# Rescheduling of the activation-form sums, highs and lows in the merge phase's fast products

A Trainium2 kernel in raw Bass, reviewed for correctness before it was run.

## The reference

~~~python
import jax, jax.numpy as jnp
from jax import lax
import numpy as np
D_MODEL = 2048
BATCH = 1
SEQ = 256
DEPTH = 1
CHUNK = 64
Q_BLOCK = 128
N_MEM = 256
EPS = 1e-6
MLA_HEADS = 16
Q_LORA_RANK = 512
KV_LORA_RANK = 512
QK_NOPE_DIM = 128
QK_ROPE_DIM = 64
V_HEAD_DIM = 128
ROPE_BASE = 10000.0
MLA_WIDTH = MLA_HEADS * V_HEAD_DIM
MLSTM_HEADS = 8
MLSTM_QK_DIM = 128
MLSTM_V_DIM = 256
MLSTM_CONV = 4
MLSTM_QK_WIDTH = MLSTM_HEADS * MLSTM_QK_DIM
MLSTM_V_WIDTH = MLSTM_HEADS * MLSTM_V_DIM
CROSS_HEADS = 4
CROSS_HEAD_DIM = 128
CROSS_WIDTH = CROSS_HEADS * CROSS_HEAD_DIM
D_FF = 5632
FFN_CONV = 3
IN_SPLITS = (Q_LORA_RANK, KV_LORA_RANK, QK_ROPE_DIM,
             MLSTM_QK_WIDTH, MLSTM_QK_WIDTH, MLSTM_V_WIDTH, MLSTM_HEADS, MLSTM_HEADS, MLSTM_V_WIDTH,
             D_MODEL, D_MODEL)
IN_WIDTH = (Q_LORA_RANK + KV_LORA_RANK + QK_ROPE_DIM + 2 * MLSTM_QK_WIDTH + MLSTM_V_WIDTH
            + 2 * MLSTM_HEADS + MLSTM_V_WIDTH + 2 * D_MODEL)
kernel_name = "hybrid_mla_mlstm_gated_streaming_layer"
def rms_norm(x, g):
    xf = x.astype(jnp.float32)
    y = xf * lax.rsqrt(jnp.mean(xf * xf, axis=-1, keepdims=True) + EPS)
    return (y * g.astype(jnp.float32)).astype(x.dtype)
def causal_dwconv(x, w):
    k_width, s = w.shape[0], x.shape[1]
    xp = jnp.pad(x, ((0, 0), (k_width - 1, 0), (0, 0)))
    return sum(xp[:, j:j + s] * w[j] for j in range(k_width))
def rope_tables(positions):
    inv_freq = ROPE_BASE ** (-jnp.arange(0, QK_ROPE_DIM, 2, dtype=jnp.float32) / QK_ROPE_DIM)
    ang = positions.astype(jnp.float32)[..., None] * inv_freq
    return jnp.cos(ang), jnp.sin(ang)
def apply_rope(x, cos, sin):
    half = x.shape[-1] // 2
    x1, x2 = x[..., :half], x[..., half:]
    return jnp.concatenate([x1 * cos - x2 * sin, x2 * cos + x1 * sin], axis=-1).astype(x.dtype)
def mla_attention(z_qa, z_kv, z_kpe, cos, sin, g_qa, w_qb, g_kva, w_kvb,
                  g_qn_nope, g_qn_pe, g_kn_nope, g_kn_pe):
    b, s, _ = z_qa.shape
    q = (rms_norm(z_qa, g_qa) @ w_qb).reshape(b, s, MLA_HEADS, QK_NOPE_DIM + QK_ROPE_DIM)
    kv = (rms_norm(z_kv, g_kva) @ w_kvb).reshape(b, s, MLA_HEADS, QK_NOPE_DIM + V_HEAD_DIM)
    q_nope = rms_norm(q[..., :QK_NOPE_DIM], g_qn_nope)
    q_pe = apply_rope(rms_norm(q[..., QK_NOPE_DIM:], g_qn_pe), cos[:, :, None], sin[:, :, None])
    k_nope = rms_norm(kv[..., :QK_NOPE_DIM], g_kn_nope)
    v = kv[..., QK_NOPE_DIM:]
    k_pe = apply_rope(rms_norm(z_kpe, g_kn_pe), cos, sin)
    scale = (QK_NOPE_DIM + QK_ROPE_DIM) ** -0.5
    outs = []
    for j in range(s // Q_BLOCK):
        q0, q1 = j * Q_BLOCK, (j + 1) * Q_BLOCK
        k_end = q1
        sc = (jnp.einsum('bqhd,bkhd->bhqk', q_nope[:, q0:q1], k_nope[:, :k_end])
              + jnp.einsum('bqhr,bkr->bhqk', q_pe[:, q0:q1], k_pe[:, :k_end])).astype(jnp.float32) * scale
        q_chunk = (q0 + jnp.arange(Q_BLOCK)) // CHUNK
        k_chunk = jnp.arange(k_end) // CHUNK
        sc = jnp.where(k_chunk[None, :] <= q_chunk[:, None], sc, -jnp.inf)
        p = jax.nn.softmax(sc, axis=-1).astype(v.dtype)
        outs.append(jnp.einsum('bhqk,bkhd->bqhd', p, v[:, :k_end]))
    return jnp.concatenate(outs, axis=1).reshape(b, s, MLA_WIDTH)
def mlstm(zq, zk, zv, zi, zf, zo, conv_qk, b_if, g_hnorm):
    b, s, _ = zq.shape
    h_, dk, dv, l_ = MLSTM_HEADS, MLSTM_QK_DIM, MLSTM_V_DIM, CHUNK
    nc = s // l_
    qk = jax.nn.silu(causal_dwconv(jnp.concatenate([zq, zk], axis=-1), conv_qk))
    def to_chunks(t, d):
        return t.astype(jnp.float32).reshape(b, nc, l_, h_, d).transpose(1, 0, 3, 2, 4)
    q = to_chunks(qk[..., :MLSTM_QK_WIDTH], dk) * (dk ** -0.5)
    k = to_chunks(qk[..., MLSTM_QK_WIDTH:], dk)
    v = to_chunks(zv, dv)
    gates = (jnp.concatenate([zi, zf], axis=-1) + b_if).astype(jnp.float32)
    def gate_chunks(t):
        return t.reshape(b, nc, l_, h_).transpose(1, 0, 3, 2)
    log_i = gate_chunks(gates[..., :h_])
    bcum = jnp.cumsum(gate_chunks(jax.nn.log_sigmoid(gates[..., h_:])), axis=-1)
    causal = jnp.tril(jnp.ones((l_, l_), dtype=bool))
    def step(carry, inp):
        c_mat, n_vec, m = carry
        qc, kc, vc, bc, ic = inp
        logw = jnp.where(causal, bc[..., :, None] - bc[..., None, :] + ic[..., None, :], -jnp.inf)
        inter = bc + m[..., None]
        m_t = jnp.maximum(inter, jnp.max(logw, axis=-1))
        w_intra = jnp.exp(logw - m_t[..., None])
        w_inter = jnp.exp(inter - m_t)
        sc = jnp.einsum('bhtd,bhsd->bhts', qc, kc) * w_intra
        num = w_inter[..., None] * jnp.einsum('bhtd,bhde->bhte', qc, c_mat) + jnp.einsum('bhts,bhse->bhte', sc, vc)
        den = w_inter * jnp.einsum('bhtd,bhd->bht', qc, n_vec) + jnp.sum(sc, axis=-1)
        h = num / jnp.maximum(jnp.abs(den), jnp.exp(-m_t))[..., None]
        b_last = bc[..., -1]
        logu = b_last[..., None] - bc + ic
        m_new = jnp.maximum(b_last + m, jnp.max(logu, axis=-1))
        decay = jnp.exp(b_last + m - m_new)
        u = jnp.exp(logu - m_new[..., None])
        c_mat = decay[..., None, None] * c_mat + jnp.einsum('bhs,bhsd,bhse->bhde', u, kc, vc)
        n_vec = decay[..., None] * n_vec + jnp.einsum('bhs,bhsd->bhd', u, kc)
        return (c_mat, n_vec, m_new), h
    init = (jnp.zeros((b, h_, dk, dv), jnp.float32), jnp.zeros((b, h_, dk), jnp.float32),
            jnp.zeros((b, h_), jnp.float32))
    _, h = lax.scan(step, init, (q, k, v, bcum, log_i))
    h = h.transpose(1, 0, 3, 2, 4).reshape(b, s, h_, dv)
    h = rms_norm(h, g_hnorm).reshape(b, s, MLSTM_V_WIDTH).astype(zq.dtype)
    return h * jax.nn.sigmoid(zo)
def cross_attend(u, mm, wq_c, wk_c, wv_c, g_cq, g_ck, wo_c):
    b, s, _ = u.shape
    n_mem = mm.shape[1]
    q = rms_norm((u @ wq_c).reshape(b, s, CROSS_HEADS, CROSS_HEAD_DIM), g_cq)
    k = rms_norm((mm @ wk_c).reshape(b, n_mem, CROSS_HEADS, CROSS_HEAD_DIM), g_ck)
    v = (mm @ wv_c).reshape(b, n_mem, CROSS_HEADS, CROSS_HEAD_DIM)
    sc = jnp.einsum('bqhd,bkhd->bhqk', q, k).astype(jnp.float32) * (CROSS_HEAD_DIM ** -0.5)
    p = jax.nn.softmax(sc, axis=-1).astype(v.dtype)
    o = jnp.einsum('bhqk,bkhd->bqhd', p, v).reshape(b, s, CROSS_WIDTH)
    return o @ wo_c
def conv_glu_ffn(u, w_up, conv_ffn, b_conv_ffn, w_down):
    h = causal_dwconv(u @ w_up, conv_ffn) + b_conv_ffn
    return (jax.nn.silu(h[..., :D_FF]) * h[..., D_FF:]) @ w_down
def hybrid_layer(x, mem, cos, sin, g_mix, w_in, g_qa, w_qb, g_kva, w_kvb, g_qn_nope, g_qn_pe,
                 g_kn_nope, g_kn_pe, conv_qk, b_if, g_hnorm, p_a, p_b, w_out, g_cross, g_mem,
                 wq_c, wk_c, wv_c, g_cq, g_ck, wo_c, g_ffn, w_up, conv_ffn, b_conv_ffn, w_down):
    split_points = [int(p) for p in np.cumsum(IN_SPLITS)[:-1]]
    z = rms_norm(x, g_mix) @ w_in
    z_qa, z_kv, z_kpe, zq, zk, zv, zi, zf, zo, gate_a, gate_b = jnp.split(z, split_points, axis=-1)
    y_a = mla_attention(z_qa, z_kv, z_kpe, cos, sin, g_qa, w_qb, g_kva, w_kvb,
                        g_qn_nope, g_qn_pe, g_kn_nope, g_kn_pe)
    y_b = mlstm(zq, zk, zv, zi, zf, zo, conv_qk, b_if, g_hnorm)
    merged = jax.nn.sigmoid(gate_a) * (y_a @ p_a) + jax.nn.sigmoid(gate_b) * (y_b @ p_b)
    x = x + merged @ w_out
    x = x + cross_attend(rms_norm(x, g_cross), rms_norm(mem, g_mem), wq_c, wk_c, wv_c, g_cq, g_ck, wo_c)
    x = x + conv_glu_ffn(rms_norm(x, g_ffn), w_up, conv_ffn, b_conv_ffn, w_down)
    return x
def setup_inputs(seed: int = 0) -> dict:
    key = jax.random.key(seed)
    ks = iter(jax.random.split(key, 64))
    f32 = jnp.float32
    def w(shape, fan_in):
        return jax.random.normal(next(ks), (DEPTH,) + shape, f32) * (fan_in ** -0.5)
    def gain(shape):
        return 1.0 + 0.05 * jax.random.normal(next(ks), (DEPTH,) + shape, f32)
    x = jax.random.normal(next(ks), (BATCH, SEQ, D_MODEL), f32)
    mem = jax.random.normal(next(ks), (BATCH, N_MEM, D_MODEL), f32)
    offset = jax.random.randint(next(ks), (BATCH, 1), 0, 4096, dtype=jnp.int32)
    positions = (offset + jnp.arange(SEQ, dtype=jnp.int32)[None, :]).astype(jnp.int32)
    b_i = 0.1 * jax.random.normal(next(ks), (DEPTH, MLSTM_HEADS), f32)
    b_f = jnp.linspace(3.0, 6.0, MLSTM_HEADS, dtype=f32)[None, :] + 0.1 * jax.random.normal(next(ks), (DEPTH, MLSTM_HEADS), f32)
    return {
        "x": x,
        "mem": mem,
        "positions": positions,
        "g_mix": gain((D_MODEL,)),
        "w_in": w((D_MODEL, IN_WIDTH), D_MODEL),
        "g_qa": gain((Q_LORA_RANK,)),
        "w_qb": w((Q_LORA_RANK, MLA_HEADS * (QK_NOPE_DIM + QK_ROPE_DIM)), Q_LORA_RANK),
        "g_kva": gain((KV_LORA_RANK,)),
        "w_kvb": w((KV_LORA_RANK, MLA_HEADS * (QK_NOPE_DIM + V_HEAD_DIM)), KV_LORA_RANK),
        "g_qn_nope": gain((QK_NOPE_DIM,)),
        "g_qn_pe": gain((QK_ROPE_DIM,)),
        "g_kn_nope": gain((QK_NOPE_DIM,)),
        "g_kn_pe": gain((QK_ROPE_DIM,)),
        "conv_qk": w((MLSTM_CONV, 2 * MLSTM_QK_WIDTH), MLSTM_CONV),
        "b_if": jnp.concatenate([b_i, b_f], axis=-1),
        "g_hnorm": gain((MLSTM_HEADS, MLSTM_V_DIM)),
        "p_a": w((MLA_WIDTH, D_MODEL), MLA_WIDTH),
        "p_b": w((MLSTM_V_WIDTH, D_MODEL), MLSTM_V_WIDTH),
        "w_out": w((D_MODEL, D_MODEL), D_MODEL),
        "g_cross": gain((D_MODEL,)),
        "g_mem": gain((D_MODEL,)),
        "wq_c": w((D_MODEL, CROSS_WIDTH), D_MODEL),
        "wk_c": w((D_MODEL, CROSS_WIDTH), D_MODEL),
        "wv_c": w((D_MODEL, CROSS_WIDTH), D_MODEL),
        "g_cq": gain((CROSS_HEAD_DIM,)),
        "g_ck": gain((CROSS_HEAD_DIM,)),
        "wo_c": w((CROSS_WIDTH, D_MODEL), CROSS_WIDTH),
        "g_ffn": gain((D_MODEL,)),
        "w_up": w((D_MODEL, 2 * D_FF), D_MODEL),
        "conv_ffn": w((FFN_CONV, 2 * D_FF), FFN_CONV),
        "b_conv_ffn": 0.01 * jax.random.normal(next(ks), (DEPTH, 2 * D_FF), f32),
        "w_down": w((D_FF, D_MODEL), D_FF),
    }
def reference(x, mem, positions, g_mix, w_in, g_qa, w_qb, g_kva, w_kvb, g_qn_nope, g_qn_pe,
              g_kn_nope, g_kn_pe, conv_qk, b_if, g_hnorm, p_a, p_b, w_out, g_cross, g_mem,
              wq_c, wk_c, wv_c, g_cq, g_ck, wo_c, g_ffn, w_up, conv_ffn, b_conv_ffn, w_down):
    cos, sin = rope_tables(positions)
    for l in range(DEPTH):
        x = hybrid_layer(x, mem, cos, sin, g_mix[l], w_in[l], g_qa[l], w_qb[l], g_kva[l], w_kvb[l],
                         g_qn_nope[l], g_qn_pe[l], g_kn_nope[l], g_kn_pe[l], conv_qk[l], b_if[l],
                         g_hnorm[l], p_a[l], p_b[l], w_out[l], g_cross[l], g_mem[l], wq_c[l], wk_c[l],
                         wv_c[l], g_cq[l], g_ck[l], wo_c[l], g_ffn[l], w_up[l], conv_ffn[l],
                         b_conv_ffn[l], w_down[l])
    return x
_drawn_inputs = setup_inputs
def setup_inputs(seed=0):
    import zlib
    import numpy as np
    out = dict(_drawn_inputs(seed))
    spreads = {}
    factors = {'g_qa': 8.0,
     'g_kva': 8.0,
     'g_qn_nope': 8.0,
     'g_qn_pe': 8.0,
     'g_kn_nope': 8.0,
     'g_kn_pe': 8.0,
     'g_hnorm': 3.684,
     'g_cross': 8.0,
     'g_mem': 7.056,
     'g_cq': 8.0,
     'g_ck': 8.0,
     'b_conv_ffn': 54.561,
     'g_ffn': 8.0}
    for name, (base, spread) in spreads.items():
        noise = np.random.default_rng([zlib.crc32(name.encode()), seed]).standard_normal(out[name].shape)
        drawn = base * np.exp(spread * noise) if base else spread * noise
        out[name] = __import__('jax').numpy.asarray(drawn.astype(out[name].dtype))
    for name, factor in factors.items():
        out[name] = (out[name] * factor).astype(out[name].dtype)
    return out
~~~

## The kernel before

This version passed the check below.

Parts that the change does not touch are left out, as marked.

~~~python
import math
import numpy as np
from contextlib import ExitStack
import concourse.bass as bass
from concourse import mybir
F32 = mybir.dt.float32
F32R = mybir.dt.float32r
BF16 = mybir.dt.bfloat16
I32 = mybir.dt.int32
ALU = mybir.AluOpType
ACT = mybir.ActivationFunctionType
AX_X = mybir.AxisListType.X
P = 128
D = 2048
T = 256
TT = T // P
KC = D // P
HALF_ROOT = math.sqrt(0.5)
EPS = 1e-6
LORA = 512
LC = LORA // P
MLA_HEADS = 16
PAIRS = MLA_HEADS // 2
NOPE, ROPE = 128, 64
ROPE_BASE = 10000.0
MLA_SCALE = float(NOPE + ROPE) ** -0.5
ML_HEADS, ML_DK, ML_DV = 8, 128, 256
ML_SCALE = float(ML_DK) ** -0.5
CROSS_HEADS = 4
CROSS_SCALE = 128.0 ** -0.5
D_FF = 5632
FC = D_FF // P
CHUNK = 64
BLK = 512
NBLK = D // BLK
KPB = KC // 2
SLOTS = 4
N_NARROW = 2
G_QA = 0
G_NARROW = G_QA + KPB
G_KV = G_NARROW + N_NARROW
G_QK = G_KV + KPB
G_MLA = G_QK + KPB
MLA_PER = 2 + 2 + KPB
G_ML = G_MLA + PAIRS * MLA_PER
G_MERGE = G_ML + NBLK * KPB
MBLOCKS = 7
MFORM = ({2: 0, 6: 1}, {2: 0, 4: 2, 6: 1}, {2: 3, 6: 4}, {2: 3, 4: 5, 6: 4}) + ({3: 6, 6: 7},) * 3
MFAST = [sorted(forms) for forms in MFORM]
MFIRST = [sum(len(at) for at in MFAST[:b]) for b in range(MBLOCKS + 1)]
MSUMS = MFIRST[MBLOCKS]
MFORMS = 8
G_GB = G_MERGE + MBLOCKS * 2 * KPB
G_WOUT = G_GB + KPB
FORM_AT = {(0, 1): 1, (0, 2): 2, (0, 5): 3, (2, 1): 4, (2, 2): 5, (2, 5): 6, (4, 2): 7}
MG_BANK = (2, 0, 4, 0)
G_WOUTS = [G_WOUT, G_WOUT + KPB]
G_WIDE = G_WOUT + 2 * KPB
WFAST = (4, 6)
WSUMS = MSUMS + len(WFAST)
WFORMS = MFORMS + len(WFAST)
WMAIN, WEXTRA = (2, 3, 6, 7), (0, 1, 4, 5)
X1_BANK = (2, 0, 0, 2)
G_CK = G_WIDE + 2 * KPB
G_CQ = G_CK + KPB
G_CV = G_CQ + KPB
G_WO = G_CV + KPB
G_UP = G_WO + NBLK * 2
UP_ITER = D_FF // BLK
UP_PER = 2 * KPB
G_DOWN = G_UP + UP_ITER * UP_PER
QN = FC // 2
FAST_AT = ((4, 7, 10, 13, 15, 17, 19), (3, 5, 7, 9, 11, 13, 15, 17, 19))
FORMS = max(len(at) for at in FAST_AT)
def _order(at):
    fast = [2 * i for i in range(1, len(at) + 1)]
    plain = [q for q in range(QN) if q not in fast]
    return [fast.pop(0) if p in at else plain.pop(0) for p in range(QN)]
ORDER = [_order(at) for at in FAST_AT]
FAST = [(j, p, ORDER[j][p] // 2 - 1) for j in range(2) for p in FAST_AT[j]]
G_END = G_DOWN + FC * 2
N5, N7, N6, N3 = (slice(i * P, (i + 1) * P) for i in range(4))
COLS = {}
_at = 0
for _name, _n in (("g_mem", KC), ("g_cross", KC), ("g_ffn", KC), ("g_qa", LC), ("g_kva", LC),
                  ("g_hnorm", KC), ("g_qn_nope", 1), ("g_kn_nope", 1), ("g_qn_pe", 1), ("g_kn_pe", 1),
                  ("g_qn_swap", 1), ("g_cq", 1), ("g_ck", 1), ("inv_freq", 1), ("b_i", 1), ("b_f", 1),
                  ("conv_qk", 64), ("conv_ffn", 2 * FC * 4), ("eps", 1)):
    COLS[_name] = _at
    _at += _n
NCOLS = _at
class Pos:
    def __init__(self, base, j=0, per=0):
        self.base, self.j, self.per = base, j, per
    def n(self, c):
        return self.base + c if self.per == 0 else self.per * self.j + (self.base + c)
    def slot(self, c):
        return (self.base + c) % SLOTS
    def landed(self, c):
        uses = (self.base + c) // SLOTS + 1
        pieces = 32 if (self.base + c) % SLOTS == 0 else 16
        return 16 * uses + pieces if self.per == 0 else (16 * self.per // SLOTS) * self.j + (16 * uses + pieces)
def build(nc, x, x_t, mem, mem_by_feature, positions, cols_d, mats_d, stream, out):
    ctx = ExitStack()
    with ctx:
        def sb(name, shape, dt=F32):
            return ctx.enter_context(nc.sbuf_tensor(name, shape, dt))
        made = {}
        def sem(name):
            if name not in made:
                made[name] = ctx.enter_context(nc.semaphore(name))
            return made[name]
        def region(name, nbytes, *plans):
            res = {}
            for plan in plans:
                with ExitStack() as s:
                    for tname, shape, dt in plan:
                        res[tname] = s.enter_context(nc.sbuf_tensor(tname, shape, dt))
            ctx.enter_context(nc.sbuf_tensor(name, [P, nbytes // 4], F32))
            return res
        cols = sb("cols", [P, NCOLS])
        mats = sb("mats", [P, 5 * P])
        ident, rot = mats[:, 0:P], mats[:, P:2 * P]
        mean_nope, mean_pe, tri = mats[:, 2 * P:3 * P], mats[:, 3 * P:4 * P], mats[:, 4 * P:5 * P]
        tiny = sb("tiny", [P, 64])
        a_tok = sb("a_tok", [P, TT, 8])
        e_tok = sb("e_tok", [P, TT, 8])
        nr = region("n_rc", 8192, [("n_hi_c", [P, 2, BLK], F32R), ("n_sum_c", [P, 2, BLK], F32)],
                    [("n_pad_c", [P, 2, BLK], F32), ("n_lo_c", [P, 2, BLK], F32R)],
                    [("wn_hi", [P, 2, BLK], F32R), ("wn_sum", [P, 2, BLK], F32)],
                    [("wn_pad_c", [P, 2, BLK], F32), ("wn_lo", [P, 2, BLK], F32R)])
        n_hi_c, n_sum_c, n_lo_c = nr["n_hi_c"], nr["n_sum_c"], nr["n_lo_c"]
        wn_hi, wn_sum, wn_lo = nr["wn_hi"], nr["wn_sum"], nr["wn_lo"]
        w_raw = sb("w_raw", [P, SLOTS, 1024])
        w_hi = sb("w_hi", [P, SLOTS, 1024], F32R)
        w_lo = sb("w_lo", [P, SLOTS, 1024], F32R)
        ur = region("u_ru", KC * 2 * T * 4, [("u", [P, KC, 2, T], F32R)],
                    [("u_hi", [P, 4, BLK], F32R), ("h_hi_b", [P, 12, 2, T], F32R)],
                    [("wu_pad", [P, 4096], F32), ("wu_sum", [P, 4, BLK], F32), ("wu_hi", [P, 4, BLK], F32R)],
                    [("wu_pad2", [P, 4096], F32), ("wu_lo", [P, 4, BLK], F32R)])
        wu_sum, wu_hi, wu_lo = (ur[n] for n in ("wu_sum", "wu_hi", "wu_lo"))
        u, u_hi, h_hi_b = (ur[n] for n in ("u", "u_hi", "h_hi_b"))
        rb = region("rb_rc", 2 * 32768,
                    [("y_a", [P, KC, 2, T], F32R), ("y_b", [P, KC, 2, T], F32R)],
                    [("rb_pad", [P, 8192], F32), ("qa_t", [P, LC, 2, T], F32R), ("kv_t", [P, LC, 2, T], F32R)],
                    [("m_pad", [P, 4 * 2 * T * 7], F32), ("m_st", [P, ML_HEADS, T], F32)],
                    [("nu_hi", [P, 2, BLK], F32R), ("nu_sum", [P, 2, BLK], F32), ("pb", [P, 2, TT, 2, BLK], F32),
                     ("gsum", [P, TT, 2, BLK], F32)],
                    [("nu_pad", [P, 2, BLK], F32), ("nu_lo", [P, 2, BLK], F32R)],
                    [("mem_t", [P, KC, 2, T], F32R), ("mem_tok", [P, TT, D], F32), ("mem_raw", [P, KC, T], F32)],
                    [("rb_pad2", [P, 8192], F32), ("ck", [P, 4, T], F32), ("cv", [P, TT, BLK], F32),
                     ("cq", [P, 4, T], F32), ("c_sq", [P, 2, BLK], F32),
                     ("c_p", [P, 4, TT, T], F32), ("c_pt", [P, 4, TT, T], F32)],
                    [("h_ff", [P, FC, T], F32), ("n_hi_pad", [P, 7, BLK], F32), ("n_sum_b", [P, 3, BLK], F32)],
                    [("h_lo", [P, FC, T], F32R), ("n_hi", [P, 7, BLK], F32R), ("n_lo_b", [P, 3, BLK], F32R)])
# ... lines 156 to 215 left out
        ps = ctx.enter_context(nc.psum_tensor("ps", [P, 8, BLK], F32))
        GEMM, ATT = 0, 4
        LAT_T = (GEMM + 2, ATT + 2)
        STORES = [(bank, (bank % 4) // 2, (2 * (bank // 4) + bank % 2) * BLK) for bank in range(4, 8)]
# ... lines 220 to 259 left out
        MEM_AT = {1: {1: 0, 3: 1, 5: 2, 7: 3}, 2: {0: 4, 1: 5, 3: 6, 5: 7}}
# ... lines 261 to 802 left out
        def _(act):
# ... lines 804 to 1021 left out
                               ).then_inc(sem("ya_hi"), 1)
            for j in range(4):
                mla_pass(Pos(G_MLA + j * MLA_PER), j, "qk" if j < 3 else "v")
            with act.Fori(0, 3) as j:
                mla_pass(Pos(G_MLA + 4 * MLA_PER, j, MLA_PER), j + 4, "v")
            mla_pass(Pos(G_MLA + 7 * MLA_PER), 7, "zo")
            def sigmoid_block(bank):
                for t in range(TT):
                    act.activation(sig[:, t, :], ps[:, bank + t, :], ACT.Sigmoid, scale=r_x0[:, t:t + 1]).then_inc(sem("sig_made"), 1)
            def stage_k(j):
                act.wait_ge(sem("cv_made"), 4)
                if j:
                    act.wait_ge(sem("ml_scored"), j)
                act.activation(k_st[:], qk[:, 2 * j + ML_HEADS:2 * j + ML_HEADS + 2, :], ACT.Copy
                               ).then_inc(sem("kv_staged"), 1)
            def exponentials(j):
                act.wait_ge(sem("ml_arg"), 4 * j + 4)
                for i in range(2):
                    act.activation(w_ml[:, i, :], w_ml[:, i, :], ACT.Exp).then_inc(sem("ml_w"), 1)
            def stage_v(j):
                act.activation(v_st[:], v_aug[:, :, 2 * j:2 * j + 2, :], ACT.Copy).then_inc(sem("kv_staged"), 1)
            def mlstm_pass(pos, j, bank):
                split(pos, 0)
                for i in range(2):
                    act.wait_ge(sem("ml_formed"), 6 * j + (i + 5))
                    act.activation(w_ml_hi[:, i, :], w_ml[:, i, :], ACT.Copy).then_inc(sem("ml_w"), 1)
                split(pos, 1)
                sigmoid_block(bank)
                split(pos, 2)
                split(pos, 3)
                split(pos, 4)
                act.wait_ge(sem("ml_hn"), 4 * j + 4)
                for i in range(2):
                    for t in range(TT):
                        n = 2 * i + t
                        if n:
                            act.wait_ge(sem("ml_ss"), 4 * j + n)
                        act.activation(junk[:], hn[:, i, t, :], ACT.Square, accum_out=tiny[:, 44 + n:45 + n]
                                       ).then_inc(sem("ml_ss"), 1)
                act.wait_ge(sem("ml_mv"), j + 1)
                act.activation(tiny[:, 48:52], tiny[:, 48:52], ACT.Sqrt).then_inc(sem("ml_rt"), 1)
                split(pos, 5)
                if j < NBLK - 1:
                    stage_k(j + 1)
                    stage_v(j + 1)
                split(pos, 6)
                if j < NBLK - 1:
                    exponentials(j + 1)
                split(pos, 7)
                for i in range(2):
                    act.wait_ge(sem("yb_T"), 2 * j + (i + 1))
                    for half in range(2):
                        n = 2 * i + half
                        act.activation(y_b[:, bass.ds(4 * j + n, 1), 0, :],
                                       ps[:, ATT + 2 + i, half * T:(half + 1) * T], ACT.Copy,
                                       scale=dcol("g_hnorm", 4 * j + n)).then_inc(sem("yb_hi"), 1)
            stage_v(0)
            act.wait_ge(sem("attended"), PAIRS)
            act.wait_ge(sem("ya_lo"), PAIRS)
            stage_k(0)
            exponentials(0)
            for j in range(NBLK):
                mlstm_pass(Pos(G_ML + j * KPB), j, GEMM + 2 * (1 - j % 2))
            sigmoid_block(GEMM + 2)
            def fast_high(g, done, total, highs):
                s = g % SLOTS
                act.wait_ge(landed[s], Pos(g).landed(0))
                act.wait_ge(w_used, g - SLOTS + 1)
                act.activation(w_hi[:, s, BLK:2 * BLK], w_raw[:, s, BLK:2 * BLK], ACT.Copy).then_inc(hi_made, 1)
                act.wait_ge(landed[s + 1], Pos(g + 1).landed(0))
                act.wait_ge(w_used, g + 1 - SLOTS + 1)
                act.activation(w_hi[:, s + 1, :], w_raw[:, s + 1, :], ACT.Copy).then_inc(hi_made, 1)
                if done:
                    act.wait_ge(sem("fast_done"), done)
                for m in range(2):
                    act.wait_ge(sem("u_sums"), 3 * done + 1 + 2 * m)
                    act.activation(highs[:, 2 * m:2 * m + 2, :], total[:, 2 * m:2 * m + 2, :], ACT.Copy
                                   ).then_inc(sem("u_high"), 1)
            def merge_form_high(i):
                hi, total, lo = m_form(i)
                act.wait_ge(sem("n_sums"), 5 * i + 5)
                act.activation(hi, total, ACT.Copy).then_inc(sem("n_high"), 1)
            def merged_high(n):
                for b in range(2):
                    act.wait_ge(sem("mg_T"), 2 * n + b + 1)
                    act.activation(mg_t[:, 4 * n + 2 * b:4 * n + 2 * b + 2, 0, :],
                                   ps[:, MG_BANK[n] + b, :].rearrange("p (k t) -> p k t", k=2), ACT.Copy
                                   ).then_inc(sem("mg_hi"), 1)
            for n in range(MBLOCKS * KPB):
                b, p = n // KPB, n % KPB
                if p == MFAST[b][-1]:
                    act.wait_ge(sem("fast_done"), MFIRST[b + 1])
                    act.activation(um_sum[:, 0, :], ps[:, m_bank(b + 1, 0), :], ACT.Copy).then_inc(sem("extras_read"), 1)
                if n == 0:
                    merge_form_high(0)
                if m_fast(n + 2) is not None:
                    fast_high(G_MERGE + 2 * (n + 2), m_fast(n + 2), um_sum, um_hi)
                else:
                    split(Pos(G_MERGE), 2 * n)
                    split(Pos(G_MERGE), 2 * n + 1)
                if (b, p) in FORM_AT:
                    merge_form_high(FORM_AT[b, p])
                if b == MBLOCKS - 1 and p == 0:
                    merged_high(0)
                if p == KPB - 1 and b >= 4:
                    act.wait_ge(sem("mg_parts"), b + 1)
                    for t in range(TT):
                        act.activation(gsum[:, t, :, :], gsum[:, t, :, :], ACT.Sigmoid, scale=r_x0[:, t:t + 1]
                                       ).then_inc(sem("sgb_made"), 1)
            for c in range(KPB):
                split(Pos(G_GB), c)
                if c in (3, 6):
                    merged_high(c // 3)
            act.wait_ge(sem("mg_made"), 3)
            for t in range(TT):
                act.activation(gsum[:, t, 0, :], ps[:, ATT + 2 + t, :], ACT.Sigmoid, scale=r_x0[:, t:t + 1]
                               ).then_inc(sem("sgb_made"), 1)
            for c in range(3):
                split(Pos(G_WOUT), c)
            merged_high(3)
            def wide_form_high(i):
                act.wait_ge(sem("n_sums"), 5 * (MFORMS + i) + 5)
                act.activation(wn_hi[:, i, :], wn_sum[:, i, :], ACT.Copy).then_inc(sem("n_high"), 1)
            for c in range(3, KPB):
                split(Pos(G_WOUT), c)
                if c == 5:
                    wide_form_high(0)
            for c in range(KPB):
                split(Pos(G_WOUTS[1]), c)
                if c in MEM_AT[1]:
                    mem_high(MEM_AT[1][c])
                if c == 0:
                    wide_form_high(1)
                if c == 1:
                    block_squares("x1", 0, 40)
                if c in (2, 6):
                    mem_squares(c // 4)
                if c == 4:
                    block_hi("x1", 0, wout_bank(0), "g_cross")
            for p in range(KPB):
                if p == WFAST[-1]:
                    act.wait_ge(sem("fast_done"), WSUMS)
                    act.activation(wu_sum[:, 0, :], ps[:, WEXTRA[0], :], ACT.Copy).then_inc(sem("extras_read"), 1)
                if p + 2 in WFAST:
                    fast_high(G_WIDE + 2 * (p + 2), MSUMS + WFAST.index(p + 2), wu_sum, wu_hi)
                else:
                    split(Pos(G_WIDE), 2 * p)
                    split(Pos(G_WIDE), 2 * p + 1)
                if p in MEM_AT[2]:
                    mem_high(MEM_AT[2][p])
                if p == 0:
                    block_squares("x1", 1, 40)
                    act.wait_ge(sem("norm_mv"), 2)
                    act.activation(tiny[:, 4:6], tiny[:, 2:4], ACT.Sqrt).then_inc(sem("norm_rt"), 1)
                if p == 1:
                    block_hi("x1", 1, wout_bank(1), "g_cross")
            def tok_squares(pre, bank):
                act.activation(c_sq[:], ps[:, bank:bank + 2, :], ACT.Square).then_inc(sem("c_sqd"), 1)
            def tok_root(pre, rms):
                act.wait_ge(sem("c_mv"), ("ck", "cq").index(pre) + 1)
                act.activation(rms, rms, ACT.Sqrt).then_inc(sem("c_rt"), 1)
            for c in range(KPB):
                split(Pos(G_CK), c)
                if c in (1, 2):
                    block_squares("x1", c + 1, 40)
                if c in (3, 4):
                    block_hi("x1", c - 1, X1_BANK[c - 1], "g_cross")
            tok_squares("ck", ATT)
            for c in range(KPB):
                split(Pos(G_CQ), c)
                if c == 1:
                    tok_root("ck", k_rms)
                if c == 5:
                    for b in range(2):
                        act.wait_ge(sem("c_tok_T"), b + 1)
                        act.activation(ck[:, 2 * b:2 * b + 2, :], ps[:, ATT + b, :].rearrange("p (h t) -> p h t", h=2),
                                       ACT.Copy, scale=g_ckq).then_inc(sem("ck_ready"), 1)
            tok_squares("cq", ATT + 2)
            for c in range(KPB - 1):
                if c != 4:
                    split(Pos(G_CV), c)
                if c == 0:
                    tok_root("cq", q_rms)
                if c == 2:
                    act.preload_act_table_set("natural_log_exp_and_others")
                    act.wait_ge(sem("c_tok_T"), 3)
                    act.activation(cq[:, 0:2, :], ps[:, ATT + 2, :].rearrange("p (h t) -> p h t", h=2), ACT.Copy
                                   ).then_inc(sem("cq_ready0"), 1)
                if c == 3:
                    for h in range(CROSS_HEADS):
                        if h == 2:
                            split(Pos(G_CV), 4)
                        act.wait_ge(sem("c_nmax"), h + 1)
                        for t in range(TT):
                            n = 2 * h + t
                            act.activation(c_p[:, h, t, :], ps[:, ATT + h, t * T:(t + 1) * T], ACT.Exp,
                                           bias=tiny[:, 8 + n:9 + n], scale=CROSS_SCALE,
                                           accum_out=tiny[:, 16 + n:17 + n]).then_inc(sem("c_exp"), 1)
                if c == 6:
                    for h in range(2):
                        act.wait_ge(sem("c_pT"), h + 1)
                        act.activation(c_pt[:, h, :, :], ps[:, ATT + h, :].rearrange("p (s t) -> p s t", s=TT),
# ... lines 1224 to 1328 left out
        def _(dve):
# ... lines 1330 to 1381 left out
            TWO_PI = 2 * np.pi
# ... lines 1383 to 1385 left out
            BIG = 1.5 * 2.0 ** 23
            PI_IN = 3.1415925
# ... lines 1388 to 1692 left out
                    dve.wait_ge(landed[s + k], Pos(g + k).landed(0))
                if done:
                    dve.wait_ge(sem("fast_done"), done)
                TTo(total[:, 0:2, :], both, b12.unsqueeze(1).broadcast_to([P, 2, BLK]), ALU.add
                    ).then_inc(sem("u_sums"), 1)
                dve.wait_ge(sem("u_sums"), 3 * done + 1)
                TTo(total[:, 2, :], total[:, 0, :], b22, ALU.add).then_inc(sem("u_sums"), 1)
                dve.wait_ge(sem("u_sums"), 3 * done + 2)
                TTo(total[:, 3, :], total[:, 2, :], b21, ALU.add).then_inc(sem("u_sums"), 1)
                dve.wait_ge(sem("u_sums"), 3 * done + 3)
            def fast_lows(g, done, total, highs, lows):
                s = g % SLOTS
                raw, high, low = (pair_slots(w, s) for w in (w_raw, w_hi, w_lo))
                dve.wait_ge(hi_made, g + 1)
                TTo(low[:, BLK:2 * BLK], raw[:, BLK:2 * BLK], high[:, BLK:2 * BLK].bitcast(F32), ALU.subtract
                    ).then_inc(lo_made, 1)
                dve.wait_ge(hi_made, g + 2)
                TTo(low[:, 2 * BLK:4 * BLK], raw[:, 2 * BLK:4 * BLK], high[:, 2 * BLK:4 * BLK].bitcast(F32), ALU.subtract
                    ).then_inc(lo_made, 1)
                for m in range(2):
                    dve.wait_ge(sem("u_high"), 2 * done + m + 1)
                    TTo(lows[:, 2 * m:2 * m + 2, :], total[:, 2 * m:2 * m + 2, :],
                        highs[:, 2 * m:2 * m + 2, :].bitcast(F32), ALU.subtract).then_inc(sem("u_low"), 1)
            def extra_sums(block, extra, total):
                e1, e5, e6, e7 = (ps[:, extra(b), :] for b in range(4))
                c11, c12, c21, c22 = (total[:, b, :] for b in range(4))
                read = sem("extras_read")
                dve.wait_ge(read, 5 * block + 1)
                TTo(c21, e6, c11, ALU.add).then_inc(read, 1)
                dve.wait_ge(read, 5 * block + 2)
                STT(c12, e5, -1.0, c21, ALU.mult, ALU.subtract).then_inc(read, 1)
                dve.wait_ge(read, 5 * block + 3)
                TTo(c21, e7, c21, ALU.add).then_inc(read, 1)
                dve.wait_ge(read, 5 * block + 4)
                STT(c22, e5, -1.0, c21, ALU.mult, ALU.subtract).then_inc(read, 1)
                dve.wait_ge(read, 5 * block + 5)
            def merge_form_sums(i):
                b = (0, 0, 1, 2, 2, 3, 4, 4)[i]
                act_t, q = m_acts[b], [p for p in MFAST[b] if MFORM[b][p] == i][0]
                hi, dst, lo = m_form(i)
                h1, h2 = n_raw[:, 0, :], n_raw[:, 1, :]
                early, late = slice(0, P), slice(P, T)
                if i in (4, 5):
                    dve.wait_ge(sem("fast_done"), MFIRST[2])
                if i == 6:
                    dve.wait_ge(w_used, G_MERGE + 4 * KPB)
                TTo(n_raw[:], act_t[:, 2 * q:2 * q + 2, 0, :].bitcast(F32), act_t[:, 2 * q:2 * q + 2, 1, :].bitcast(F32),
                    ALU.add).then_inc(sem("n_sums"), 1)
                dve.wait_ge(sem("n_sums"), 5 * i + 1)
                TTo(dst[:, N5], h2[:, late], h1[:, late], ALU.subtract).then_inc(sem("n_sums"), 1)
                TTo(dst[:, N7], h1[:, early], h1[:, late], ALU.subtract).then_inc(sem("n_sums"), 1)
                dve.wait_ge(sem("n_sums"), 5 * i + 3)
                STT(dst[:, N6], dst[:, N5], -1.0, h1[:, early], ALU.mult, ALU.subtract).then_inc(sem("n_sums"), 1)
                dve.wait_ge(sem("n_sums"), 5 * i + 4)
                TTo(dst[:, N3], dst[:, N6], h2[:, early], ALU.add).then_inc(sem("n_sums"), 1)
            def merge_form_low(i):
                hi, total, lo = m_form(i)
                dve.wait_ge(sem("n_high"), i + 1)
                TTo(lo, total, hi.bitcast(F32), ALU.subtract).then_inc(sem("n_low"), 1)
            def part(tensor, n):
                return tensor[:, n // 2, :, n % 2, :]
            def merge_main(b):
                dst = (pa[:, 0], pa[:, 1], pb[:, 0], pb[:, 1], gsum[:], gsum[:], gsum[:])[b]
                dve.wait_ge(w_used, G_MERGE + 2 * KPB * (b + 1))
                for t in range(TT):
                    main = ps[:, m_bank(b, 2 * t):m_bank(b, 2 * t) + 2, :]
                    done = TTo(dst[:, t], main, um_sum[:, 2 * t:2 * t + 2, :], ALU.add)
                done.then_inc(sem("mg_parts"), 1)
            def gate_a(n):
                dve.wait_ge(sem("sgb_made"), TT * n)
                step(TTo(part(pa, n), part(pa, n), gsum[:, :, 1, :], ALU.mult))
            def gate_b(n):
                dve.wait_ge(sem("sgb_made"), TT * (n + 1))
                step(TTo(part(pb, n), part(pb, n), gsum[:, :, 0, :], ALU.mult))
                TTo(part(pb, n), part(pb, n), part(pa, n), ALU.add).then_inc(sem("mg_made"), 1)
            def merged_low(n):
                for b in range(2):
                    dve.wait_ge(sem("mg_hi"), 2 * n + b + 1)
                    TTo(mg_t[:, 4 * n + 2 * b:4 * n + 2 * b + 2, 1, :],
                        ps[:, MG_BANK[n] + b, :].rearrange("p (k t) -> p k t", k=2),
                        mg_t[:, 4 * n + 2 * b:4 * n + 2 * b + 2, 0, :].bitcast(F32), ALU.subtract
                        ).then_inc(sem("mg_lo"), 1)
            merge_form_sums(0)
            merge_form_low(0)
            for n in range(MBLOCKS * KPB):
                b, p = n // KPB, n % KPB
                if p == MFAST[b][-1]:
                    extra_sums(b, lambda c: m_bank(b + 1, c), um_sum)
                if p == KPB - 1:
                    merge_main(b)
                done = m_fast(n + 2)
                if done is not None:
                    g = G_MERGE + 2 * (n + 2)
                    if p + 2 == MFAST[b][0] and b:
                        dve.wait_ge(sem("mg_parts"), b)
                    fast_sums(g, done, um_sum)
                    fast_lows(g, done, um_sum, um_hi, um_lo)
                else:
                    split(Pos(G_MERGE), 2 * n)
                    split(Pos(G_MERGE), 2 * n + 1)
                if (b, p - 1) in FORM_AT:
                    merge_form_low(FORM_AT[b, p - 1])
                if (b, p) in FORM_AT:
                    merge_form_sums(FORM_AT[b, p])
                if (b, p) == (1, 5):
                    dve.wait_ge(sem("sig_made"), TT * (NBLK + 1))
                    dve.wait_ge(sem("mg_parts"), 1)
                    step(TTo(part(pa, 0), part(pa, 0), sig[:], ALU.mult))
                if b in (5, 6) and p == 3:
                    gate_a(b - 4)
                if b in (5, 6) and p == 5:
                    gate_b(b - 5)
                if b == MBLOCKS - 1 and p == 0:
                    merged_low(0)
            for c in range(KPB):
                split(Pos(G_GB), c)
                if c == 0:
                    gate_a(3)
                    gate_b(2)
                if c in (3, 6):
                    merged_low(c // 3)
            gate_b(3)
            for c in range(3):
                split(Pos(G_WOUT), c)
            merged_low(3)
            def x1_add(n):
                dve.wait_ge(w_used, G_WOUTS[n] + KPB)
                for t in range(TT):
                    if n == 0:
                        dve.wait_ge(sem(f"x_again{t}"), 16)
                    xs = x_tok[:, t, n * BLK:(n + 1) * BLK]
                    TTo(xs, ps[:, wout_bank(n) + t, :], xs, ALU.add).then_inc(sem("x1_made"), 1)
            def wide_form_sums(i):
                f, q, dst = MFORMS + i, WFAST[i], wn_sum[:, i, :]
                h1, h2 = wn_raw[:, 0, :], wn_raw[:, 1, :]
                early, late = slice(0, P), slice(P, T)
                TTo(wn_raw[:], mg_t[:, 2 * q:2 * q + 2, 0, :].bitcast(F32), mg_t[:, 2 * q:2 * q + 2, 1, :].bitcast(F32),
                    ALU.add).then_inc(sem("n_sums"), 1)
                dve.wait_ge(sem("n_sums"), 5 * f + 1)
                TTo(dst[:, N5], h2[:, late], h1[:, late], ALU.subtract).then_inc(sem("n_sums"), 1)
                TTo(dst[:, N7], h1[:, early], h1[:, late], ALU.subtract).then_inc(sem("n_sums"), 1)
                dve.wait_ge(sem("n_sums"), 5 * f + 3)
                STT(dst[:, N6], dst[:, N5], -1.0, h1[:, early], ALU.mult, ALU.subtract).then_inc(sem("n_sums"), 1)
                dve.wait_ge(sem("n_sums"), 5 * f + 4)
                TTo(dst[:, N3], dst[:, N6], h2[:, early], ALU.add).then_inc(sem("n_sums"), 1)
            def wide_form_low(i):
                dve.wait_ge(sem("n_high"), MFORMS + i + 1)
                TTo(wn_lo[:, i, :], wn_sum[:, i, :], wn_hi[:, i, :].bitcast(F32), ALU.subtract
                    ).then_inc(sem("n_low"), 1)
            for c in range(3, KPB):
                split(Pos(G_WOUT), c)
                if c == 5:
                    wide_form_sums(0)
                if c == 7:
                    wide_form_low(0)
            TTo(g_ckq, col("g_cq"), col("g_ck"), ALU.mult)
            x1_add(0)
            for c in range(KPB):
                split(Pos(G_WOUTS[1]), c)
                if c == 0:
                    wide_form_sums(1)
                if c in MEM_AT[1]:
                    mem_low(MEM_AT[1][c])
                if c == 2:
                    wide_form_low(1)
                if c == 4:
                    block_lo("x1", 0, wout_bank(0), "g_cross")
                if c == 7:
                    dve.wait_ge(sem("norm_ss"), TT + TT)
                    TS(tiny[:, 2:4], tiny[:, 0:2], 1.0 / D, EPS, ALU.mult, ALU.add).then_inc(sem("norm_mv"), 1)
            x1_add(1)
            for p in range(KPB):
                if p == WFAST[-1]:
                    extra_sums(MBLOCKS, lambda c: WEXTRA[c], wu_sum)
                if p == 2:
                    block_lo("x1", 1, wout_bank(1), "g_cross")
                if p + 2 in WFAST:
                    g, done = G_WIDE + 2 * (p + 2), MSUMS + WFAST.index(p + 2)
                    fast_sums(g, done, wu_sum)
                    fast_lows(g, done, wu_sum, wu_hi, wu_lo)
                else:
                    split(Pos(G_WIDE), 2 * p)
                    split(Pos(G_WIDE), 2 * p + 1)
                if p in MEM_AT[2]:
                    mem_low(MEM_AT[2][p])
                if p == 1:
                    dve.wait_ge(sem("norm_rt"), 2)
                    dve.reciprocal(r_mem, tiny[:, 4:6]).then_inc(sem("norm_r"), 1)
                    step(TS(eps_mem, tiny[:, 2:4], EPS, None, ALU.mult))
            late = x_tok[:, :, 2 * BLK:4 * BLK]
            TTo(late, late, wu_sum[:].rearrange("p (t n) c -> p t (n c)", t=TT), ALU.add).then_inc(sem("wide_sums"), 1)
            dve.wait_ge(w_used, G_CK)
            dve.wait_ge(sem("wide_sums"), 1)
            for n in range(2):
                for t in range(TT):
                    xs = x_tok[:, t, (2 + n) * BLK:(3 + n) * BLK]
                    TTo(xs, ps[:, WMAIN[2 * t + n], :], xs, ALU.add).then_inc(sem("x1_made"), 1)
            def by_head(a):
                return a.rearrange("p t (h d) -> p (t h) d", d=P)
            def tok_norm(pre, rms, bank, dst):
                dve.wait_ge(sem("c_rt"), ("ck", "cq").index(pre) + 1)
                step(dve.reciprocal(rms, rms))
                TTo(dst.rearrange("p (g d) -> p g d", d=P), by_head(ps[:, bank:bank + 2, :]),
                    rms.unsqueeze(2).broadcast_to([P, 8, P]), ALU.mult).then_inc(sem("c_tok"), 1)
# ... lines 1897 to 2097 left out
def lay_out(i):
# ... lines 2099 to 2180 left out
    for name in ("g_qn_pe", "g_kn_pe"):
        put(name, np.tile(np.asarray(i[name])[0], 2))
    pe_gain = np.asarray(i["g_qn_pe"])[0]
    put("g_qn_swap", np.tile(np.concatenate([pe_gain[ROPE // 2:], pe_gain[:ROPE // 2]]), 2))
    inv = f(ROPE_BASE) ** (-np.arange(0, ROPE, 2, dtype=f) / f(ROPE))
    put("inv_freq", np.tile(inv.astype(f), 4))
# ... lines 2187 to 2209 left out
def kernel(**inputs):
# ... lines 2211 to 2214 left out
    for name, a in lay_out(inputs).items():
        a = np.ascontiguousarray(a)
        arrays[f"in_{name}"] = a
        args.append(nc.dram_tensor(f"in_{name}", a.shape, mybir.dt.from_np(a.dtype), kind="ExternalInput").ap())
    out = nc.dram_tensor("out", (T, D), F32, kind="ExternalOutput").ap()
# ... lines 2220 to 2223 left out
~~~

## The change

The merge phase prepares eight sets of activation sums for its fast block products, each in three steps: Vector sums, a Scalar rounding to the high part, and a Vector subtraction for the low part. The change replaces the single table `FORM_AT` with `FORM_SUMS`, `FORM_HIGH` and `FORM_LOW`, so that each step has its own position. The sums of forms 3 and 6 move up from position 5 to position 2 of their blocks, right after forms 2 and 5. Their highs and lows then follow one per position, which leaves the later positions free for the weight splits.

~~~diff
--- before.py
+++ after.py
@@ -51,9 +51,11 @@
 MSUMS = MFIRST[MBLOCKS]
 MFORMS = 8
 G_GB = G_MERGE + MBLOCKS * 2 * KPB
 G_WOUT = G_GB + KPB
-FORM_AT = {(0, 1): 1, (0, 2): 2, (0, 5): 3, (2, 1): 4, (2, 2): 5, (2, 5): 6, (4, 2): 7}
+FORM_SUMS = {(0, 1): (1,), (0, 2): (2, 3), (2, 1): (4,), (2, 2): (5, 6), (4, 2): (7,)}
+FORM_HIGH = {(0, 1): 1, (0, 2): 2, (0, 3): 3, (2, 1): 4, (2, 2): 5, (2, 3): 6, (4, 2): 7}
+FORM_LOW = {(0, 2): 1, (0, 3): 2, (0, 4): 3, (2, 2): 4, (2, 3): 5, (2, 4): 6, (4, 3): 7}
 MG_BANK = (2, 0, 4, 0)
 G_WOUTS = [G_WOUT, G_WOUT + KPB]
 G_WIDE = G_WOUT + 2 * KPB
 WFAST = (4, 6)
@@ -1118,10 +1120,10 @@
                     fast_high(G_MERGE + 2 * (n + 2), m_fast(n + 2), um_sum, um_hi)
                 else:
                     split(Pos(G_MERGE), 2 * n)
                     split(Pos(G_MERGE), 2 * n + 1)
-                if (b, p) in FORM_AT:
-                    merge_form_high(FORM_AT[b, p])
+                if (b, p) in FORM_HIGH:
+                    merge_form_high(FORM_HIGH[b, p])
                 if b == MBLOCKS - 1 and p == 0:
                     merged_high(0)
                 if p == KPB - 1 and b >= 4:
                     act.wait_ge(sem("mg_parts"), b + 1)
@@ -1789,12 +1791,12 @@
                     fast_lows(g, done, um_sum, um_hi, um_lo)
                 else:
                     split(Pos(G_MERGE), 2 * n)
                     split(Pos(G_MERGE), 2 * n + 1)
-                if (b, p - 1) in FORM_AT:
-                    merge_form_low(FORM_AT[b, p - 1])
-                if (b, p) in FORM_AT:
-                    merge_form_sums(FORM_AT[b, p])
+                if (b, p) in FORM_LOW:
+                    merge_form_low(FORM_LOW[b, p])
+                for i in FORM_SUMS.get((b, p), ()):
+                    merge_form_sums(i)
                 if (b, p) == (1, 5):
                     dve.wait_ge(sem("sig_made"), TT * (NBLK + 1))
                     dve.wait_ge(sem("mg_parts"), 1)
                     step(TTo(part(pa, 0), part(pa, 0), sig[:], ALU.mult))
~~~

## The check

The check is the build for the chip, then a run in the instruction-level simulator with its race detector on. The run must end, and the outputs must be finite and agree with the reference within bounds. The ways it can end:

A. it passes
B. a data race: two accesses to the same memory (SBUF, PSUM or DRAM) that nothing orders, a PSUM bank conflict among them
C. a semaphore race: a wait that different increments can meet, or an increment or clear that is not ordered with a wait and can change what the wait sees
D. deadlock or hang: instructions wait on each other for ever, whether the build finds the cycle, the simulator stops, or the run times out
E. NaN or inf turns up in an output or on the way
F. wrong values: finite, but they differ from the reference by more than the check allows
G. a read of memory that was never written or still holds another tile's data, or an access out of bounds
H. the build refuses the kernel: no space, an operand or instruction that the hardware rules do not allow, or a check of the builder such as low-precision accumulation
I. the chip stops the program with an error

## The review, before the run

**Scratch `n_raw` between consecutive forms (highest risk).** `merge_form_sums(i)` first overwrites all of `n_raw` with `TTo(n_raw[:], ...)`. It then derives N5, N7, N6 and N3 from its halves `h1` and `h2`. The last instruction, `TTo(dst[:, N3], dst[:, N6], h2[:, early], ALU.add)`, still reads `n_raw[:, 1, 0:128]`. Its increment takes `n_sums` to 5i+5, but the last wait inside the function is for 5i+4.

In the old schedule the closing order came from `merge_form_low(i)`, which always ran before `merge_form_sums(i + 1)`. It waits for `n_high` i+1, and ScalarE gives that only after `act.wait_ge(sem("n_sums"), 5 * i + 5)`.

The new table holds `(0, 2): (2, 3)`, and the loop calls the two sums back to back. For form 2 the Vector engine has waited for `n_sums` >= 14, and N3 will make it 15. Form 3 has no guard at its head, because the guards cover only `i in (4, 5)` and `i == 6`. Its write of `n_raw` is therefore issued with no wait for 15. This is a write after a read on one engine with no semaphore between the two.

`(2, 2): (5, 6)` repeats it: 29 is known and 30 is needed. The wait of form 6, `w_used >= G_MERGE + 4 * KPB`, is about TensorE having finished blocks 0 and 1. It says nothing about form 5's N3.

**Does same-engine order suffice for the detector?** The code suggests not.
- Before the first fast sum of a block there is `dve.wait_ge(sem("mg_parts"), b)`. It protects only `um_sum`, which `merge_main` read on the same engine.
- `extra_sums` waits for 5·block+3 before `TTo(c21, e7, c21, ...)`. The earlier write of `c21` is already covered, so that wait protects only the STT's read.
- ScalarE waits on `ml_ss` between successive writes of `junk`.

The language pages also say that same-engine waits are often required. On silicon the values might survive, since the reader is issued first, but the check has a race detector.

**Counts of `n_sums`, `n_high`, `n_low`.** The forms still run in order 0 to 7 on every engine, with five increments per form, so the thresholds 5i+1 to 5i+5 keep their meaning. Each form from 1 to 7 appears once in each table. `merge_main` increments only after its second add, so the code relies on in-order completion within an engine. That makes a semaphore race unlikely.

**Deadlock.** Form 2: sums at (0,2), high at (0,2), low at (0,3). Form 3: sums at (0,2), high at (0,3), low at (0,4). Forms 5 and 6 follow the same pattern in block 2. No low precedes its high, and no high waits for a later Vector position. Form 6's `w_used` threshold is the end of block 1. The fast preparation runs two positions ahead under a `w_used` wait of `g - SLOTS + 1`, so that threshold should have passed before (2,2).

**Consumers.** Form 3 is first needed at (2,2), and form 6 at (4,3). Both are made earlier than before.

**Sources.** Form 3 reads `y_b` chunks 4 and 5, finished in mLSTM pass 2. Form 6 reads `m_acts[4]` chunks 6 and 7, which should be ready by then.

**Destinations.** `m_form` is not shown. Forms 4 and 5 keep the `fast_done >= MFIRST[2]` wait, which is 5. Form 6 keeps its wait for the region over `y_a`. Form 3 had no reuse wait before, so its slot appears free from the start. Three positions earlier is a small residual doubt.

**Shapes, numerics, build.** The instructions and operands are unchanged. There are no new tiles, PSUM banks or dtypes.

The place that deserves the least trust is the boundary from form 2's N3 to form 3's write of `n_raw`.

Chances: A 0.19, B 0.73, C 0.03, D 0.02, E 0.00, F 0.02, G 0.01, H 0.00, I 0.00.

Forecast: B

## The result

The version failed with a data race.

~~~text
RaceCondition: Single-core race (core 0)
WRITE(n_raw) without proper synchronization with prior op READ(n_raw) which is DVE instruction #721, but this WRITE is only synchronized with DVE instructions through #720.
Prior Instruction I-10924 : DVE TensorTensor wait:S[n_sums]>=14 out=[dt.float32@nm_sum_set+1408:[[2048, 128], [1, 128]]] in=[dt.float32@nm_sum_set+1280:[[2048, 128], [1, 128]], dt.float32@n_raw_set+256:[[512, 128], [1, 128]]] op=AluOpType.add  update:S[n_sums]++1
Current Instruction I-10925 : DVE TensorTensor out=[dt.float32@n_raw_set:[[512, 128], [1, 512]]] in=[dt.float32@y_b_set+2048:[[8192, 128], [512, 2], [1, 256]], dt.float32@y_b_set+2304:[[8192, 128], [512, 2], [1, 256]]] op=AluOpType.add  update:S[n_sums]++1
~~~

## The repair

A later version passed the same check. Against the failing version:

~~~diff
--- before.py
+++ after.py
@@ -1728,18 +1728,20 @@
                 dve.wait_ge(read, 5 * block + 4)
                 STT(c22, e5, -1.0, c21, ALU.mult, ALU.subtract).then_inc(read, 1)
                 dve.wait_ge(read, 5 * block + 5)
             def merge_form_sums(i):
                 b = (0, 0, 1, 2, 2, 3, 4, 4)[i]
                 act_t, q = m_acts[b], [p for p in MFAST[b] if MFORM[b][p] == i][0]
                 hi, dst, lo = m_form(i)
                 h1, h2 = n_raw[:, 0, :], n_raw[:, 1, :]
                 early, late = slice(0, P), slice(P, T)
+                if i in (3, 6):
+                    dve.wait_ge(sem("n_sums"), 5 * i)
                 if i in (4, 5):
                     dve.wait_ge(sem("fast_done"), MFIRST[2])
                 if i == 6:
                     dve.wait_ge(w_used, G_MERGE + 4 * KPB)
                 TTo(n_raw[:], act_t[:, 2 * q:2 * q + 2, 0, :].bitcast(F32), act_t[:, 2 * q:2 * q + 2, 1, :].bitcast(F32),
                     ALU.add).then_inc(sem("n_sums"), 1)
                 dve.wait_ge(sem("n_sums"), 5 * i + 1)
                 TTo(dst[:, N5], h2[:, late], h1[:, late], ALU.subtract).then_inc(sem("n_sums"), 1)
                 TTo(dst[:, N7], h1[:, early], h1[:, late], ALU.subtract).then_inc(sem("n_sums"), 1)
~~~

## Why

**The fault.** It is the pair of entries in `FORM_SUMS` that put two forms at one position: `(0, 2): (2, 3)` and `(2, 2): (5, 6)`. The loop `for i in FORM_SUMS.get((b, p), ()):` then calls `merge_form_sums` twice with nothing between the calls. Both calls use the same scratch, `n_raw`.

**The order inside one call.** Five instructions raise `n_sums`: the sum into `n_raw`, then N5, N7, N6 and N3. For form 2 they take the count to 11, 12, 13, 14 and 15. The last wait is `dve.wait_ge(sem("n_sums"), 5 * i + 4)`, which is 14 and covers N6. N3 follows it and reads `h2[:, early]`. No instruction in the function waits for 15.

**The message, matched to the code.**
- The prior instruction waits for `S[n_sums]>=14` and reads `n_raw_set+256`. That is `n_raw[:, 1, 0:128]`, or `h2[:, early]`, so it is N3 of form 2. Its output is at 1408 = 2·512 + 384, the N3 quarter of form 2's slot.
- The current instruction writes all 512 elements of `n_raw` and carries no wait. It reads `y_b_set+2048`, which is chunk 4 at 512 elements per chunk. Form 3 has `MFORM[2] = {2: 3, ...}`, so q is 2 and the chunk is 2q = 4.
- "Only synchronized with DVE instructions through #720" is the wait for 14: #720 is N6 and #721 is N3.

So form 3 overwrites what form 2's N3 reads, and no wait orders the two.

**Why the version before passed.** Every form's sums came after the low of the form before it. `merge_form_low` waits on `n_high` i+1, and ScalarE raises that only after `act.wait_ge(sem("n_sums"), 5 * i + 5)`. The edge back to N3 thus went through ScalarE, as a side effect of the schedule. The new tables keep it for forms 1, 2, 4, 5 and 7: the previous low still comes first, at the same position for forms 2 and 5 because the low is traced before the sums. Forms 3 and 6 lost it.

**The repair.** `if i in (3, 6): dve.wait_ge(sem("n_sums"), 5 * i)` makes form 3 wait for 15 and form 6 for 30. Those are the counts after N3 of forms 2 and 5. The wait stands before the write of `n_raw`, so it adds exactly the missing edge. It is a cure, not a way round the check, and it keeps the new schedule. The diff changes nothing else; the neighbouring guards for forms 4, 5 and 6 concern other memory and are untouched.

**What is not settled.** The message names only the pair 2 and 3. That 5 and 6 would also be refused follows from the same count (29 known, 30 needed). Form 6's `w_used` wait covers TensorE only through block 1, while form 5 belongs to block 3. No run of a repair that guards only form 3 is shown. `m_form` and the TensorE code are in lines left out.

## On a chip

Nothing shown proves harm on a chip: the Trainium skill's page "VectorE: DVE Perf Modes" measures stale same-engine reads after writes without a semaphore, but gives no measurement of a write overtaking an earlier instruction's read. The reader is issued first in a strict FIFO and streams 128 elements, so wrong values look unlikely. That is an inference from the code and the skill's pages, and the page named above also says an instruction that is not held can start before the pipe has emptied.

## The review in hindsight

The review was right about the letter and the place. The deciding step was to compare the last wait in `merge_form_sums`, 5i+4, with the last increment, 5i+5. It then asked which line had supplied the missing edge in the old schedule, and found it in `merge_form_low(i)` by way of ScalarE's wait for 5i+5. The figure 14 is in the tool's message, and its #720 against #721 is the same gap as 14 against 15.

The second useful step was to ask whether one engine's order is enough for the detector, and to answer from the kernel itself. The wait for 5·block+3 in `extra_sums` guards only an earlier read of `c21` by the same engine, so the code already pays for this kind of edge.

It also checked the wait that seemed to protect form 6, and showed that `w_used` orders TensorE and not form 5's N3. No real flaw affects the forecast. The remark that form 6's inputs "should be ready by then" was left open, and the repaired version's pass gives no sign of trouble there.

## What to carry to other kernels

When a schedule change puts two calls of a helper back to back, compare the helper's last wait with its last increment. Any instruction after that wait may still be open when the next call overwrites shared scratch. Look for orderings that the old schedule gave as a side effect, such as a round trip through another engine, and replace each one that the move removes with an explicit wait. The race detector here wants that wait even when reader and writer run on the same engine.
